# A change to a kernel

A Trainium2 kernel in raw Bass. Each change is traced through the code before it is run; then its result is given, and at the end why.

## The inputs

From the reference program:

~~~python
D_MODEL = 1024
BATCH = 1
SEQ = 256
DEPTH = 2
EPS = 1e-6
ROPE_THETA = 10000.0
D_FF = 2816
GDN_HEADS = 4
GDN_DK = 128
GDN_DV = 128
GDN_CONV = 4
GDN_CHUNK = 64
RET_HEADS = 4
RET_DK = 64
RET_DV = 128
RET_CHUNK = 64
DIL_HEADS = 4
DIL_DH = 128
DIL_PATTERNS = ((128, 1), (512, 4), (2048, 16))
DIFF_HEADS = 4
DIFF_DK = 64
DIFF_DV = 128
Q_BLOCK = 128
GDN_QK_W = GDN_HEADS * GDN_DK
GDN_V_W = GDN_HEADS * GDN_DV
GDN_CONV_W = 2 * GDN_QK_W + GDN_V_W
RET_QK_W = RET_HEADS * RET_DK
RET_V_W = RET_HEADS * RET_DV
IN0_SPLITS = (GDN_CONV_W, GDN_V_W, GDN_HEADS, GDN_HEADS, RET_QK_W, RET_QK_W, RET_V_W, RET_V_W)
IN0_W = sum(IN0_SPLITS)
MIX0_W = GDN_V_W + RET_V_W
DIL_W = DIL_HEADS * DIL_DH
DIFF_QK_W = DIFF_HEADS * 2 * DIFF_DK
DIFF_V_W = DIFF_HEADS * DIFF_DV
IN1_SPLITS = (DIL_W, DIL_W, DIL_W, DIFF_QK_W, DIFF_QK_W, DIFF_V_W)
IN1_W = sum(IN1_SPLITS)
MIX1_W = DIL_W + DIFF_V_W
MEM_LEN = 256
GROUP_WIDTH = D_MODEL // 2
D_MIX = 3 * GROUP_WIDTH
MOBA_HEAD_DIM = 64
def setup_inputs(seed=0):
    out = dict(first_inputs(seed))
    for name, value in second_inputs(seed + 1).items():
        if name != "x":
            out[name + "_2"] = value
    return out
def setup_inputs(seed=0):
    import zlib
    import numpy as np
    out = dict(_drawn_inputs(seed))
    spreads = {}
    factors = {'l0_ffn1_norm': 3.757,
     'l0_gdn_norm': 5.034,
     'l0_ffn2_norm': 6.21,
     'l1_ffn1_norm': 6.699,
     'l1_mix_norm': 3.939,
     'l1_lambda_q1': 5.287,
     'l1_lambda_k1': 7.792,
     'l1_lambda_q2': 4.146,
     'l1_lambda_k2': 7.163,
     'l1_diff_norm': 6.354,
     'l1_ffn2_norm': 8.0,
     'norm_g_2': 4.076,
     'moba_q_norm_2': 8.0,
     'moba_k_norm_2': 8.0,
     'hgrn_lb_logits_2': 3.26,
     'hgrn_o_norm_2': 6.318,
     'mem_norm_g_2': 8.0,
     'mem_q_norm_2': 8.0,
     'mem_k_norm_2': 8.0}
    for name, (base, spread) in spreads.items():
        noise = np.random.default_rng([zlib.crc32(name.encode()), seed]).standard_normal(out[name].shape)
        drawn = base * np.exp(spread * noise) if base else spread * noise
        out[name] = jnp.asarray(drawn.astype(out[name].dtype))
    for name, factor in factors.items():
        out[name] = (out[name] * factor).astype(out[name].dtype)
    return out
~~~

## The kernel

This version passes the check below. Parts that the changes do not touch are left out, as marked.

~~~python
import math
from contextlib import ExitStack
import numpy as np
import concourse.bass as bass
from concourse import mybir
F32 = mybir.dt.float32
F32R = mybir.dt.float32r
I32 = mybir.dt.int32
U32 = mybir.dt.uint32
ALU = mybir.AluOpType
ACT = mybir.ActivationFunctionType
AX = mybir.AxisListType.X
P = 128
SEQ = 256
TILES = SEQ // P
D = 1024
DC = D // P
D_FF = 2816
UPW = 256
UPS = D_FF // UPW
PANEL = DC * UPW
QUARTER = PANEL // 4
SLOTS = 3
# ... lines 24 to 29 left out
COUNTS = [("ffn0", 3 * UPS), ("in0", 14), ("out0", 4), ("ffn1", 3 * UPS), ("ffn2", 3 * UPS),
          ("in1", 12), ("out1", 4), ("ffn3", 3 * UPS), ("mem0", 4), ("in2_0", 20), ("out2_0", 6),
          ("mem1", 4), ("in2_1", 20), ("out2_1", 6)]
BASE = {}
PANELS = 0
for _name, _n in COUNTS:
    BASE[_name] = PANELS
# ... lines 37 to 53 left out
def tables():
    i = np.arange(P)
    part, free = i[:, None], i[None, :]
# ... lines 57 to 122 left out
LATE = {name: (BASE[name] + N_OF[name] + SLOTS - 1, min(BASE[name] + N_OF[name] + SLOTS, PANELS)) for name in DOWNS}
UNCOUNTED = {"out_part", "half", "half_hi", "half_lo", "gate_first", "up_first", "first_hi", "first_lo", "ffn_down", "logs", "split_hi", "split_lo", "ffn", "panel", "load", "store"}
PAIRS = DC // 2
FIRST_SLOT = {"mem0": 0, "pre0": 8, "mem1": 4, "pre1": 0}
# ... lines 127 to 129 left out
def lagged(steps, units):
    return sum(rounds(steps, units), [])
def merge(*chains):
    return [sum((c[i] for c in chains if i < len(c)), []) for i in range(max(map(len, chains)))]
def weave(chain, pieces, places):
    out, rest = [], []
    pieces = sorted(zip(places, range(len(pieces)), pieces))
    for i, r in enumerate(chain):
        out += r + rest
        rest = []
        while pieces and pieces[0][0] <= i:
            out += rest
            first, *rest = pieces.pop(0)[2]
            out.append(first)
# ... lines 144 to 150 stand in the diff
        late = [half_split(s, 1) for s in rest if s[1] in HALVED]
    out[-1] += late
    return out
HALVED = {"split_hi": "half_hi", "split_lo": "half_lo"}
def half_split(step, part):
    e, kind, (n,) = step
    return e, HALVED[kind], (n, part)
NORM_COLS = [("pe", "cn_sum", 1), ("act", "cn_sq", 0), ("act", "cn_rstd", 1), ("dve", "cn_use", 1)]
ATTEND = [("pe", "turn_p", 2), ("pe", "scores", 0), ("pe", "attend", 3), ("act", "p_cols", 2), ("dve", "divide", 1),
# ... lines 160 to 162 left out
ROPE = [("pe", "swap", 0), ("dve", "rope", 0)]
NORM_ROPE = NORM_COLS + [("pe", "swap", 2), ("dve", "rope", 2)]
BESIDE_0 = [0, 0, 1, 2, 2, 4, 5, 6, 7, 8, 9, 11, 13, 15, 17, 19]
BESIDE_1 = [0, 0, 1, 1, 2, 3, 4, 5]
# ... lines 167 to 172 stand in the diff
        out += [("act", "split_hi", (n,)), ("dve", "split_lo", (n,))]
    return out
def square_sums(tag):
# ... lines 176 to 179 left out
    before = RESIDUALS.get(tag)
# ... lines 181 to 188 left out
def mem_turns(a):
    return [("pe", "turn_x", ("mem0", b)) for b in (a, a + 1)] + columns("mem0", a) + columns("mem0", a + 1)
def norm_steps(tag):
    before = RESIDUALS.get(tag, "")
# ... lines 193 to 195 left out
def panel_steps(name, extra=None, start=0, stop=None):
    return sum(panel_list(name, extra, start, stop), [])
def panel_list(name, extra=None, start=0, stop=None):
    all_ = []
    for k in range(start, N_OF[name] if stop is None else stop):
        out = []
# ... lines 202 to 208 stand in the diff
            out += splits(n + SLOTS)[:1 if n + SLOTS == late[0] - 1 else 2]
        out += (extra or {}).get(k, [])
    return all_
def ffn_tail(f, tag):
    b = BASE[f"ffn{f}"]
    out = []
    for p in range(FFN_LOOP, len(FFN_PARTS)):
# ... lines 216 to 218 left out
        if p < len(FFN_PARTS) - 2:
            out += splits(b + p + SLOTS)
        elif p == len(FFN_PARTS) - 2:
            out.append(("act", "split_hi", (b + p + SLOTS,)))
        if FFN_PARTS[p][0] == "both":
            out += norm_pairs(tag, (0,))
        if FFN_PARTS[p] == ("late", 4):
# ... lines 226 to 228 left out
        if FFN_PARTS[p] == ("late", 1) and f == 3:
# ... lines 230 to 281 left out
                     ("pe", "level", r - 2), ("dve", "level_in", r - 2)] if 0 <= v < 8])
    return out + [[("pe", "hgrn_out", (l, g)) for g in (0, 1)]], ahead
def paired_heads(l):
# ... lines 285 to 291 stand in the diff
        if p in (0, 1):
            out[a] += norm("cn_rstd", p)
        if p in (1, 2):
            out[a] += norm("cn_use", p - 1)
        out[b] += pair(p + 1, ("pe", "scores")) if p < 3 else [("pe", "scores", ((f"matt{l}", h),)) for h in (0, 1)]
        out[b] += pair(p, ("pe", "turn_p"), ("dve", "divide"), ("act", "p_cols"))
        out[c] += pair(p, ("pe", "attend"))
    single = lambda h, *steps: [(e, k, ((f"matt{l}", h),)) for e, k in steps if 0 <= h < 4]
    for r in range(4 + 2):
        out[8 + r] += single(r, ("dve", "mask_max"), ("act", "exp")) + single(r - 1, ("dve", "divide"))
        out[8 + r] += (single(r + 1, ("pe", "scores")) if r else []) + single(r - 1, ("pe", "turn_p"), ("act", "p_cols")) + single(r - 2, ("pe", "attend"))
    return out
def last_mixer(l):
# ... lines 305 to 317 left out
        chains += [[[]] * (h + 1) + [[load]]]
    if l:
        chains += [[[]] * (h + 7) + sum(([[("pe", "turn_back", (b,)), ("act", "rows_back", (b,))], []] for b in range(PAIRS)), [])]
    places = [n + r for r in BESIDE_2]
    if l:
        places[:4] = [0, 1, 2, 2]
    panels = panel_list(f"in2_{l}", None, 4)
    panels[-1] = [x for x in panels[-1] if x[1] != "evacuate"]
    out = weave(merge(*chains), halves(panels), places)
    return (out + late_splits(f"in2_{l}") + [("dve", "gate_out", ((f"matt{l}", g),)) for g in (0, 1)]
            + y_splits(l, 8) + y_splits(l, 10))
def late_splits(name):
    n = BASE[name] + N_OF[name]
    return splits(n + 1, n + 2)
def y_splits(l, b):
# ... lines 333 to 337 left out
def mem_norm(l):
    tag = f"mem{l}"
    return [("pool", "load", (tag,))] + row_stats(tag, 0) + row_stats(tag, 1) + \
        [("dve", "scale", (tag, t)) for t in (0, 1)] + [("pe", "turn_x", (tag, b)) for b in range(PAIRS)]
def all_columns(tag):
    return sum((columns(tag, b) for b in range(PAIRS)), [])
def scaled(tag):
    return sum(([("dve", "norm_x", (tag, b))] + columns(tag, b) for b in range(PAIRS)), [])
def order():
# ... lines 347 to 383 left out
    ropes = [[(e, k, (("r128", g),)) for g in pair for e, k, _ in ROPE] for pair in ((0, 2), (1, 3))]
    heads = rounds(SCORES_FIRST, [("dif", h) for h in range(4)] + [("dil", h) for h in range(4)])
    pair = lambda *steps: [(e, k, (("fo", g),)) for e, k in steps for g in (0, 1)]
    norms = [pair(("act", "cn_sq")), pair(("pe", "cn_sum"), ("act", "cn_rstd"), ("dve", "cn_use"))]
# ... lines 388 to 392 left out
    first, *others = panel_list("mem0")
    out += norm_steps("final") + first
    out += [("pe", "norm_sum", ("final",)), ("act", "rstd", ("final",)), others[0][0]]
    out += [(e, k, a) for b in range(PAIRS) for e, k, a in
            (("dve", "final_x", (2 * b,)), ("dve", "final_x", (2 * b + 1,)), ("act", "sq", ("pre0", b)))] + square_sums("pre0")
    out += others[0][1:]
    for l in range(2):
        if l:
            out += [("pe", "norm_sum", ("pre1",)), ("act", "rstd", ("pre1",))] + others[0]
# ... lines 402 to 409 stand in the diff
            beside[1] = beside[1] + [("dve", "angle", ())]
            beside[3] = [("act", "sines", ())]
        out += panel_steps(f"in2_{l}", beside, 0, 4) + [("act", "logs", ())] + last_mixer(l)
        if l == 0:
            turns = [("pe", "turn_x", ("mem1", b)) for b in range(PAIRS)]
            out += panel_steps("out2_0", {1: [("dve", "scale", ("mem1", t)) for t in (0, 1)]}, 0, 4) + turns + all_columns("mem1") + panel_steps("out2_0", None, 4)
            first, *others = panel_list("mem1")
            out += [(e, k, a) for b in range(PAIRS) for e, k, a in (("dve", "residual", ("out2_0", b)), ("act", "sq", ("pre1", b)))]
            out += square_sums("pre1") + late_splits_of("out2_0") + first
# ... lines 419 to 432 left out
def at(engine, kind, *args):
    return COUNT_AT[engine, kind, args]
def build(nc, x_in, mem_in, pos_in, panels, gains, small_in, tab0, tab1, tab2, tab3, out):
    with ExitStack() as ctx:
        def sb(name, shape, dt=F32):
            return ctx.enter_context(nc.sbuf_tensor(name, shape, dt))
        def sem(name):
            return ctx.enter_context(nc.semaphore(name))
        raw = sb("raw", [P, SLOTS, PANEL])
# ... lines 442 to 445 left out
        act_hi, act_lo = act_two[:, :, 0], act_two[:, :, 1]
        g_two = sb("g_two", [P, 4, 2, SEQ], F32R)
        pair = sb("pair", [P, 2048])
# ... lines 449 to 458 left out
        work = sb("work", [P, WORK])
        ps = ctx.enter_context(nc.psum_tensor("ps", [P, 8, 512], F32))
# ... lines 461 to 547 left out
        r_c, ab_s = stat[:, 102:104], stat[:, 104:120]
        zero4 = stat[:, 97:98]
        lbd, lbn, lbl = stat[:, 4:12], stat[:, 12:20], stat[:, 20:28]
        done = {e: sem(f"{e}_done") for e in ("pe", "act", "dve", "pool")}
        pe_done, act_done, dve_done, pool_done = (done[e] for e in ("pe", "act", "dve", "pool"))
        act_chain, dve_chain = sem("act_chain"), sem("dve_chain")
        panel_loaded = [sem(f"panel_loaded_{i}") for i in range(SLOTS)]
        panel_hi, panel_lo, panel_used = sem("panel_hi"), sem("panel_lo"), sem("panel_used")
        gate_added, gate_scaled = sem("gate_added"), sem("gate_scaled")
        silu_done, silu_scaled, up_added = sem("silu_done"), sem("silu_scaled"), sem("up_added")
        gate_read, gate_hi, gate_ready = sem("gate_read"), sem("gate_hi"), sem("gate_ready")
        first_hi, first_lo = sem("first_hi"), sem("first_lo")
        upper_hi = sem("upper_hi")
        upper_order = [a[0] for e, k, a in ORDER if (e, k) == ("act", "half_hi") and a[1] == 0]
        x_loaded = [sem(f"x_loaded_{b}") for b in range(PAIRS)]
        first_loaded = [[sem(f"first_loaded_{n}_{b}") for b in range(PAIRS - 1)] + [panel_loaded[n]] for n in (0, 1)]
        loads = ["gains", "const"] + [a[0] for e, k, a in ORDER if k == "load"]
# ... lines 565 to 570 stand in the diff
        for g in range(2):
            ropes["r64", g] = (rqk[:, 2 * g:2 * g + 2], tab(1, "swap64"), tab(1, "cos64"), tab(1, "sin64"), 3 - g, evac("in0", 11))
        for g in range(4):
            ropes["r128", g] = (cqk[:, 2 * g:2 * g + 2], tab(2, "swap128"), tab(2, "cos128"), tab(2, "sin128"), 6 + g // 2,
                                evac("in1", 4 + g))
            ropes["r64b", g] = (dqk[:, 2 * g:2 * g + 2], tab(2, "swap64"), tab(2, "cos64"), tab(2, "sin64"), 6 + g // 2,
                                evac("in1", g))
# ... lines 578 to 581 left out
        rope_index = {a[0]: i for i, a in enumerate(rope_list)}
        def bank_of(name, k):
            return 4 + (BASE[name] + k) % 2
# ... lines 585 to 622 left out
        att_list = [a[0] for e, k, a in ORDER if k == "scores"]
        att_index = {u: i for i, u in enumerate(att_list)}
# ... lines 625 to 630 left out
        def score_bank(unit, m, back=False):
# ... lines 632 to 634 left out
                return 1 if two(unit) or (i and two(att_list[i - 1])) else 2
            return m if two(unit) else i % 2
        def spans(full):
            return [(0, 256), (256, 512)] if full else [(0, 128), (128, 384)]
# ... lines 639 to 645 stand in the diff
            dest["in0", 8 + k] = (blocks(rg, k), "cols", ACT.Copy)
            dest["in0", 10 + k] = (blocks(rqk, k), "cols", ACT.Copy)
            dest["in0", 12 + k] = (rows(rv, k), "rows", ACT.Copy)
            dest["in1", 8 + k] = (rows(dv, k), "rows", ACT.Copy)
            dest["in1", 10 + k] = (rows(cv, k), "rows", ACT.Copy)
            for l in range(2):
                dest[f"in2_{l}", k] = (blocks(fh, k), "cols", ACT.Copy)
                dest[f"in2_{l}", 2 + k] = (blocks(qh, k), "cols", ACT.Silu)
                dest[f"in2_{l}", 4 + k] = (rows(ih, k), "rows", ACT.Copy)
                dest[f"in2_{l}", 16 + k] = (blocks(qm, k), "cols", ACT.Copy)
                dest[f"in2_{l}", 18 + k] = (rows(mo_v, k), "rows", ACT.Copy)
                dest[f"mem{l}", k] = (blocks(km, k), "cols", ACT.Copy)
                dest[f"mem{l}", 2 + k] = (rows(vm, k), "rows", ACT.Copy)
# ... lines 659 to 665 left out
                dest[f"in2_{l}", 10 + k] = (blocks(z2, k), "cols", ACT.Copy)
        def sum_bank(tag):
            return 0 if tag in ("ffn0", "ffn3") else 7
        def part_of(n):
# ... lines 670 to 676 stand in the diff
            a = 8 + 2 * i if i < 2 else 4
            return act_two[:, a:a + 2] if i in (0, 1, UPS - 1) else g_two[:, 2 * (i % 2):2 * (i % 2) + 2]
        def blocks_again(k):
            return g_two[:, 0:4] if k == 2 else act_two[:, 8:12]
        def g_of(i):
            return g_kept[:, i - 2] if 2 <= i < 8 else pair[:, 1024:1536]
# ... lines 683 to 688 left out
        def slot_of(tag, c):
            return (c + 4) % DC if tag == "ffn1" else (FIRST_SLOT.get(tag, 0) + c) % 12
        def turned(tag, b):
            if tag == "mem0":
                return ps[:, b]
            return ps[:, (0 if tag == "ffn0" else 4) + b]
        def rows_of(tag):
            return mem0_rows if tag == "mem0" else xn_rows
# ... lines 697 to 726 left out
        def out_block(l, b):
            first = (FIRST_SLOT[f"pre{l}"] + (b if b < 4 else b - 4)) % 12
# ... lines 729 to 737 left out
        def load_quarter(engine, n, b):
            c = slice(QUARTER * b, QUARTER * b + QUARTER)
            engine.dma_start(raw[:, n, c], panels[n][:, c]).then_inc(first_loaded[n][b], 16)
        @block.sync
        def _(sp):
            sp.dma_start(const[:], tab0).then_inc(loaded["const"], 16)
            sp.dma_start(gain_rows, gains).then_inc(loaded["gains"], 16)
            for b in range(PAIRS):
                c = slice(SEQ * b, SEQ * b + SEQ)
                sp.dma_start(xn_rows[:, :, c], x_in[:, :, c]).then_inc(x_loaded[b], 16)
                load_quarter(sp, 0, b)
            for b in range(PAIRS):
                load_quarter(sp, 1, b)
            def load_panel(n):
                if n >= SLOTS:
                    sp.wait_ge(panel_lo, n - SLOTS + 1)
                s, (kind, i, b) = n % SLOTS, part_of(n)
                if kind in ("early", "late"):
                    a = 0 if kind == "early" else D // 2
                    for m in range(2):
# ... lines 758 to 763 stand in the diff
                        source = b + (n - b + 2) % 4
                    if b in (BASE["in2_0"], BASE["in2_1"]) and n - b < 4:
                        source = b + (n - b + 2) % 4
                    sp.dma_start(raw[:, s], panels[source]).then_inc(panel_loaded[s], 16)
# ... lines 768 to 770 left out
        def _(pool):
            def load(tag):
                if tag == "tab1":
                    pool.wait_ge(panel_used, 2)
                if tag in last_use:
                    pool.wait_ge(done[last_use[tag][0]], at(*last_use[tag]))
                to, of_ = places[tag]
                pool.dma_start(to, of_).then_inc(loaded[tag], 16)
# ... lines 779 to 792 left out
            def add(tag, b):
# ... lines 794 to 796 left out
                nc.gpsimd.tensor_tensor(pair[:, 0:512], pair[:, 0:512], pair[:, 512 * b:512 * b + 512], ALU.add).then_inc(pool_done, 1)
# ... lines 798 to 805 left out
        def _(pe):
            def three(o, l, r, start, stop, shared=False):
                pe.matmul(o, l[0], r[0], start=start, stop=False, skip_group_check=shared)
                pe.matmul(o, l[0], r[1], start=False, stop=False, skip_group_check=shared)
                return pe.matmul(o, l[1], r[0], start=False, stop=stop, skip_group_check=shared)
            def weight(slot, c, a, n, width):
                return [w[:, slot, c * width + a:c * width + a + n] for w in (w_hi, w_lo)]
            def product(slot, bank, form, half, c, first, shared, slots=range(DC)):
                o = ps[:, bank, SEQ * half:SEQ * (half + 1)]
                a = slots[c]
                if form == "cols":
                    l = weight(slot, c, P * half, P, UPW)
                    r = [act_hi[:, a, :], act_lo[:, a, :]]
                else:
                    l = [act_hi[:, a, P * half:P * half + P], act_lo[:, a, P * half:P * half + P]]
                    r = weight(slot, c, 0, UPW, UPW)
                return three(o, l, r, first, c == DC - 1, shared)
            def up(slot, bank, form, n, j=None, step=0, parts=(0, 1), slots=range(DC)):
                pe.wait_ge(panel_lo, of(j, n + 1, step))
# ... lines 825 to 830 stand in the diff
                pe.wait_ge(panel_lo, n + 1)
                if tag.startswith("mem"):
                    pe.wait_ge(dve_done, at("dve", "x_lo", tag, 7 if tag == "mem0" else 3))
                for c in range(DC):
                    pe.wait_ge(dve_done, at("dve", "x_lo", tag, c))
                    for half in (0, 1):
                        ins = product(slot, bank, form, half, c, c == 0 and half == 0, True, [slot_of(tag, i) for i in range(DC)])
                ins.then_inc(panel_used, 1)
            def up_two(slot, bank, n, j=None, step=0, slots=range(DC), tag=None, columns=range(DC)):
                if n > 1:
                    pe.wait_ge(panel_lo, of(j, n + 1, step))
                for c in columns:
                    if n < 2 and c % 2 == 0:
                        pe.wait_ge(first_lo if c < DC - 2 else panel_lo, 3 * n + c // 2 + 1 if c < DC - 2 else n + 1)
                    if tag:
                        pe.wait_ge(dve_done, at("dve", "x_lo", tag, c))
                    w = [weight(slot, c, P * half, P, UPW) for half in (0, 1)]
                    for half in (0, 1):
                        pe.matmul(grid(ps[:, bank + half], 2), w[half][0], act_two[:, slots[c]], start=c == 0, stop=False)
                    for half in (0, 1):
                        ins = pe.matmul(ps[:, bank + half, 0:SEQ], w[half][1], act_hi[:, slots[c]], start=False, stop=c == DC - 1)
                if columns[-1] == DC - 1:
                    ins.then_inc(panel_used, 1)
            def down(slot, parts, first, last, n, bank=0, pieces=range(DC)):
                pe.wait_ge(panel_lo, n + 1)
# ... lines 856 to 862 left out
                if pieces[-1] == DC - 1:
                    ins.then_inc(panel_used, 1)
            def down_rows(slot, parts, first, last, n):
                pe.wait_ge(panel_lo, n + 1)
# ... lines 867 to 874 left out
                ins.then_inc(panel_used, 1)
# ... lines 876 to 897 left out
            def ffn(f):
                b, c = BASE[f"ffn{f}"], f * UPS
                for p in range(2, FFN_LOOP):
# ... lines 901 to 910 left out
                    else:
                        if (f, i) == (0, 0):
                            pe.wait_ge(dve_done, at("dve", "keep_x", PAIRS - 1))
                        pe.wait_ge(panel_lo, b + p + 1)
                        pe.wait_ge(gate_ready, c + 2 * i + 2)
                        down_half(f, p, 0, [blocks_of(2 * i), blocks_of(2 * i + 1)], range(4), i == 0, False).then_inc(panel_used, 1)
# ... lines 917 to 919 left out
            def ffn_down(f, p):
                kind, i = FFN_PARTS[p]
                c = f * UPS
                pe.wait_ge(panel_lo, BASE[f"ffn{f}"] + p + 1)
                if kind == "both":
                    pe.wait_ge(gate_ready, c + UPS)
                    down_half(f, p, 0, [blocks_of(UPS - 1)], (0, 2), False, True)
                    down_half(f, p, 1, [blocks_of(UPS - 1)], (1, 3), False, False).then_inc(panel_used, 1)
                else:
# ... lines 929 to 932 left out
                    down_half(f, p, 1, g, range(4), i == 0, p == len(FFN_PARTS) - 1).then_inc(panel_used, 1)
            def panel(name, k, parts=(0, 1), pieces=range(DC)):
                n = BASE[name] + k
                if name.startswith("out"):
# ... lines 937 to 944 left out
                    else:
                        b = ((2 * k + 8) % 12 + FIRST_SLOT["pre" + name[-1]]) % 12
                    parts = (act_hi[:, b:b + 2], act_lo[:, b:b + 2])
                    if name == "out2_1":
                        down_rows(n % SLOTS, parts, k == 0, k == N_OF[name] - 1, n)
                    else:
                        down(n % SLOTS, parts, k == 0, k == N_OF[name] - 1, n, 2 if name == "out0" else 0, pieces)
                else:
# ... lines 953 to 958 stand in the diff
                    elif name.startswith("in2"):
                        pe.wait_ge(act_done, at("act", "evacuate", "mem" + name[-1], k + 2))
                    if k:
                        up(n % SLOTS, bank_of(name, k), dest[name, k][1], n, parts=parts, slots=[slot_of(tag, i) for i in range(DC)])
                    else:
                        up_by_column(n % SLOTS, bank_of(name, k), dest[name, k][1], n, tag)
            def half_panel(name, k, half):
                panel(name, k, (half,))
            def out_part(name, k, a, b):
                panel(name, k, pieces=range(a, b))
            def turn_gains():
# ... lines 970 to 972 left out
                for c in range(DC):
                    ins = pe.transpose(ps[:, 7, n * c:n * c + n], gain_rows[:, P * c:P * c + P], ident[0:n, 0:n])
                ins.then_inc(pe_done, 1)
            def turn_x(tag, b):
                if tag == "ffn0":
                    pe.wait_ge(x_loaded[b], 16)
                else:
                    pe.wait_ge(dve_done, at("dve", "scale", tag, 1))
# ... lines 981 to 999 left out
            def norm_sum(tag):
# ... lines 1001 to 1005 left out
                pe.matmul(o, cst("ones"), pair[:, SEQ:2 * SEQ], start=False, stop=True).then_inc(pe_done, 1)
# ... lines 1007 to 1011 left out
            def ab_mm():
# ... lines 1013 to 1015 left out
                pe.wait_ge(panel_lo, n + 1)
# ... lines 1017 to 1021 left out
                used.then_inc(panel_used, 1)
# ... lines 1023 to 1122 left out
            def ret_out(h):
                pe.wait_ge(dve_done, at("dve", "ret_decay", h))
                pe.wait_ge(act_done, at("act", "evacuate", "in0", 13))
                weighted(ps[:, 4 + h // 2, SEQ * (h % 2):SEQ * (h % 2) + SEQ], rv[:, 0, P * h:P * h + P], rv[:, 1, P * h:P * h + P],
                         ret_p[h][:, 0:SEQ], ret_p[h][:, SEQ:384]).then_inc(pe_done, 1)
            def swap(unit):
                values, matrix, _, _, bank, ready = ropes[unit]
                pe.wait_ge(done[ready[0]], at(*ready))
# ... lines 1131 to 1140 left out
            def cn_sum(unit):
                src, ones, _, _, _, _, _, bank, _ = norms[unit]
                pe.wait_ge(act_done, at("act", "cn_sq", unit))
# ... lines 1144 to 1147 left out
                if unit[0][:2] == "sq":
                    pe.wait_ge(act_done, at("act", "evacuate", "in2_" + unit[0][2], 18 + unit[1]))
                pe.matmul(ps[:, bank], ones, sq[norm_index[unit] % 2], start=True, stop=True).then_inc(pe_done, 1)
            def scores(unit):
                maps, _, _, full, _, _, _, ready = atts[unit]
                pe.wait_ge(done[ready[0]], at(*ready))
# ... lines 1154 to 1177 left out
                else:
                    ins = pe.transpose(bank[:, SEQ:384], p[:, second + P:second + SEQ], ident)
                ins.then_inc(pe_done, 1)
            def attend(unit):
# ... lines 1182 to 1187 stand in the diff
                    pe.wait_ge(dve_done, at("dve", "cn_use", ("ho" + unit[0][4:], 1)))
                    pe.wait_ge(act_done, at("act", "evacuate", "in2_" + unit[0][4:], 19))
                if unit[0].startswith("matt") and unit[1] % 2 == 0:
                    pe.wait_ge(dve_done, at("dve", "gate_out", ("moba" + unit[0][4:], unit[1] // 2)))
# ... lines 1192 to 1230 left out
        def _(act):
# ... lines 1232 to 1236 left out
            def split_hi(n, j=None, step_=0):
                s = n % SLOTS
                act.wait_ge(panel_loaded[s], 16 * loads_of(n))
                if n >= SLOTS:
                    act.wait_ge(panel_used, of(j, n - SLOTS + 1, step_))
                nc.scalar.activation(w_hi[:, s], raw[:, s], ACT.Copy).then_inc(panel_hi, 1)
            def half_hi(n, part):
                s, h = n % SLOTS, PANEL // 2
                if part == 0:
                    act.wait_ge(panel_loaded[s], 16 * loads_of(n))
                    act.wait_ge(panel_used, n - SLOTS + 1)
                c = slice(h * part, h * part + h)
                nc.scalar.activation(w_hi[:, s, c], raw[:, s, c], ACT.Copy).then_inc(panel_hi if part else upper_hi, 1)
            def first_hi_(n, b):
                c = slice(QUARTER * b, QUARTER * b + QUARTER)
                act.wait_ge(first_loaded[n][b], 16)
                nc.scalar.activation(w_hi[:, n, c], raw[:, n, c], ACT.Copy).then_inc(first_hi if b < PAIRS - 1 else panel_hi, 1)
# ... lines 1254 to 1262 left out
            def again_hi(f, k):
                p = next(p for p, part in enumerate(FFN_PARTS) if AGAIN.get(part) == k)
                act.wait_ge(panel_used, BASE[f"ffn{f}"] + p + 1)
# ... lines 1266 to 1277 left out
            def row_rstd(tag, t):
                step(nc.scalar.activation(rstd[:, t:t + 1], sumsq[:, 2 * t + 1:2 * t + 2], ACT.Ln, bias=half_mean[:, t:t + 1],
                                          scale=1 / D))
                nc.scalar.activation(rstd[:, t:t + 1], rstd[:, t:t + 1], ACT.Exp, scale=-0.5).then_inc(act_done, 1)
            def sq_(tag, b):
                src, (e, *ready) = squared(tag, b)
                act.wait_ge(done[e], at(e, *ready))
                if tag == "ffn0":
                    act.wait_ge(dve_done, at("dve", "x_lo", tag, 2 * b + 1))
                nc.scalar.activation(grid(pair[:, 512 * b:512 * b + 512], 2), src, ACT.Square).then_inc(act_done, 1)
            def rstd_(tag):
                act.wait_ge(pe_done, at("pe", "norm_sum", tag))
                step(nc.scalar.activation(r_b[:], ps[:, sum_bank(tag), 0:SEQ], ACT.Ln, bias=cst("eps"), scale=1 / D))
                nc.scalar.activation(r_b[:], r_b[:], ACT.Exp, scale=-0.5).then_inc(act_done, 1)
            def x_hi(tag, c):
                src, (e, *ready) = column_of(tag, c)
                act.wait_ge(done[e], at(e, *ready))
                if tag == "ffn0":
                    act.wait_ge(dve_done, at("dve", "gain_cols"))
                if tag == "mem0":
                    act.wait_ge(panel_used, BASE["ffn3"] + (FFN_LOOP if c < 4 else FFN_LOOP + 2))
                if tag == "mem1":
                    act.wait_ge(panel_used, BASE["out2_0"] + (2 if c < 4 else 4))
                if tag == "pre0" and c >= 4:
                    act.wait_ge(panel_used, BASE["mem0"] + N_OF["mem0"])
                if tag == "pre1":
                    act.wait_ge(panel_used, BASE["out2_0"] + N_OF["out2_0"] if c < 4 else BASE["mem1"] + N_OF["mem1"])
                nc.scalar.activation(act_hi[:, slot_of(tag, c)], src, ACT.Copy, scale=gain_col(tag, c)).then_inc(act_done, 1)
            def rows_back(b):
                act.wait_ge(pe_done, at("pe", "turn_back", b))
                act.wait_ge(pe_done, at("pe", "hgrn_out", 1, 1))
# ... lines 1309 to 1323 stand in the diff
                e, *ready = evac(name, k)
                act.wait_ge(done[e], at(e, *ready))
                for z in (z0, rg) if name == "in0" else (z2[:, 0:4], z2[:, 4:8], z2[:, 8:12]):
                    ins = nc.scalar.activation(z, z, ACT.Silu)
                ins.then_inc(act_done, 1)
            def tap(p):
                act.wait_ge(pool_done, at("pool", "zero"))
                act.wait_ge(loaded["small"], 16)
                act.wait_ge(dve_done, at("dve", "evacuate", "in0", p))
                for i in range(2):
                    b = 2 * p + i
                    ins = nc.scalar.activation(conv_out(b), raw_qkv[:, b, 4:260], ACT.Copy, scale=sm("conv", 4 * b + 3))
# ... lines 1336 to 1343 left out
            def ab_exp():
                act.wait_ge(dve_done, at("dve", "ab_scale"))
                nc.scalar.activation(grid(b_exp, 2), grid(ab_s, 2)[:, :, 0:4], ACT.Exp, scale=-1.0).then_inc(act_done, 1)
# ... lines 1347 to 1361 left out
            def copy_back(to, bank, n=4):
                return nc.scalar.activation(to, grid(ps[:, bank], n), ACT.Copy).then_inc(act_done, 1)
# ... lines 1364 to 1387 left out
            def cn_sq(unit):
                src, *_, ready = norms[unit]
                act.wait_ge(done[ready[0]], at(*ready))
# ... lines 1391 to 1393 left out
                nc.scalar.activation(grid(sq[norm_index[unit] % 2], 2), src, ACT.Square).then_inc(act_done, 1)
            def cn_rstd(unit):
                _, _, inv, _, _, _, _, bank, _ = norms[unit]
                i = norm_index[unit]
                act.wait_ge(pe_done, at("pe", "cn_sum", unit))
# ... lines 1399 to 1401 left out
                nc.scalar.activation(rs[i % 2], rs[i % 2], ACT.Exp, scale=-0.5).then_inc(act_done, 1)
# ... lines 1403 to 1421 left out
            def y_hi(l, b):
                act.wait_ge(dve_done, at("dve", "gate_out", (f"moba{l}" if b < 4 else f"matt{l}", b // 2 % 4)))
                act.wait_ge(panel_used, BASE[f"in2_{l}"] + N_OF[f"in2_{l}"])
                nc.scalar.activation(act_hi[:, out_block(l, b)], z2[:, b:b + 2], ACT.Copy).then_inc(act_done, 1)
# ... lines 1426 to 1458 left out
        def _(dve):
# ... lines 1460 to 1472 left out
            def half_lo(n, part):
# ... lines 1474 to 1480 left out
                if part:
                    ins.then_inc(panel_lo, 1)
            def first_lo_(n, b):
# ... lines 1484 to 1488 left out
                tt(w_lo[:, n, c], raw[:, n, c], w_hi[:, n, c].bitcast(F32), ALU.subtract).then_inc(first_lo if b < PAIRS - 1 else panel_lo, 1)
            def split_lo(n, j=None, step_=0):
                s = n % SLOTS
                dve.wait_ge(panel_hi, of(j, n + 1, step_))
                tt(w_lo[:, s], raw[:, s], w_hi[:, s].bitcast(F32), ALU.subtract).then_inc(panel_lo, 1)
            def ffn(f):
                b, c = BASE[f"ffn{f}"], f * UPS
                for p in range(FFN_LOOP):
                    kind, i = FFN_PARTS[p]
                    if kind == "gate":
                        a = gate_bank(f, i)
                        dve.wait_ge(panel_used, b + p + 1)
# ... lines 1501 to 1508 left out
                    elif kind == "up":
                        a = up_bank(f, i)
                        dve.wait_ge(panel_used, b + p + 1)
# ... lines 1512 to 1538 left out
            def residual(name, b):
                if b < PAIRS - 1:
                    dve.wait_ge(bank_ready, 3 * DOWNS.index(name) + b + 1)
                else:
                    dve.wait_ge(panel_used, BASE[name] + N_OF[name])
# ... lines 1544 to 1549 left out
            def last_rows(t, half):
                if (t, half) != (TILES - 1, 1):
                    dve.wait_ge(bank_ready, 3 * DOWNS.index("out2_1") + 2 * t + half + 1)
                else:
                    dve.wait_ge(panel_used, BASE["out2_1"] + N_OF["out2_1"])
                c = slice(512 * half, 512 * half + 512)
                finish(tt(x_rows[:, t, c], ps[:, 2 * t + half], x_rows[:, t, c], ALU.add))
            def scale(tag, t):
                dve.wait_ge(act_done, at("act", "row_rstd", "mem0", t))
# ... lines 1559 to 1575 left out
            def x_lo(tag, c):
                src, _ = column_of(tag, c)
# ... lines 1578 to 1580 left out
            def evacuate(name, k):
                to, _, _ = dest[name, k]
                dve.wait_ge(panel_used, BASE[name] + k + 1)
# ... lines 1584 to 1682 left out
            def cn_use(unit):
                src, _, _, k, to, gate, b, _, _ = norms[unit]
# ... lines 1685 to 1693 left out
            def gate_out(unit):
                gate, bank, last = gates[unit]
                dve.wait_ge(pe_done, at("pe", "attend", last))
                src = grid(ps[:, bank], 2)
# ... lines 1698 to 1705 left out
            def mask_max(unit):
                maps, _, _, full, mask, _, k, _ = atts[unit]
                i = att_index[unit]
                dve.wait_ge(pe_done, at("pe", "scores", unit))
                if i >= 2:
                    dve.wait_ge(pe_done, at("pe", "turn_p", att_list[i - 2]))
                for m in range(len(maps)):
                    for q, (a, b) in enumerate(spans(full)):
                        to, s = probs[:, i % 2, m, a:b], ps[:, score_bank(unit, m), a:b]
# ... lines 1715 to 1764 left out
            def f_abs(l):
                dve.wait_ge(act_done, at("act", "evacuate", f"in2_{l}", 1))
# ... lines 1767 to 1800 left out
            def gap_f(l, v):
                if v >= 2:
                    dve.wait_ge(pool_done, at("pool", "k_level", l, v - 2))
                to = dec_f[v % 2]
# ... lines 1805 to 1840 left out
def kernel(**inputs):
# ... lines 1842 to 1864 left out
    panels = np.stack(stream)
# ... lines 1866 to 1898 left out
~~~

## The check

Each version is built for the chip and then run in the instruction-level simulator with its race detector on. The run must end, and the outputs must be finite and agree with the reference within bounds. A version can fail by a data race, a semaphore race, a deadlock, NaN or inf, wrong values, a read of memory that it has not written, or a refusal by the build. The simulator fills memory that was never written with NaN and refuses most reads of bytes that still belong to an earlier tile.

## Change 1, to the kernel above

~~~diff
--- before.py
+++ after.py
@@ -144,7 +144,7 @@
     return out + rest + sum((p[2] for p in pieces), [])
 def halves(panels):
     out, late = [], []
-    panels = panels[:-2] + [[x for x in p[:2] if x[1] in ("panel", "evacuate")] for p in panels[-2:]]
+    panels = panels[:-2] + [[x for x in p if x[1] in ("panel", "evacuate")] for p in panels[-2:]]
     for (_, _, args), *rest in panels:
         now = [half_split(s, 0) if s[1] in HALVED else s for s in rest]
         out += [[("pe", "half", (*args, 0)), *late], [("pe", "half", (*args, 1)), *now]]
@@ -167,6 +167,9 @@
 BESIDE_2 = [-13, -13, -12, -12, -11, -11, -10, -10, -9, -9, -8, -8, -7, -7, -6, -6, -5, -5, -4, -4, -3, -3, -2, -2,
             -1, 0, 1, 2, 3, 4, 5, 6]
 EVACUATED_BY_DVE = {("in0", k) for k in range(12)}
+WIDE = [("in0", 12), ("in1", 8), ("in1", 10), ("mem0", 2), ("in2_0", 4), ("in2_0", 18), ("mem1", 2), ("in2_1", 4), ("in2_1", 18)]
+def wide_of(name, k):
+    return next(((i, k - first) for i, (m, first) in enumerate(WIDE) if m == name and first <= k < first + 2), None)
 def late_splits_of(before):
     out = [("dve", "split_lo", (LATE[before][0] - 1,))]
     for n in range(*LATE[before]):
@@ -202,7 +205,10 @@
         all_.append(out)
         n = BASE[name] + k
         out.append(("pe", "panel", (name, k)))
-        if not name.startswith("out"):
+        wide = wide_of(name, k)
+        if wide:
+            out += [("act", "evacuate", (name, k - 1)), ("act", "evacuate", (name, k))][:2 * wide[1]]
+        elif not name.startswith("out"):
             out.append(("dve" if (name, k) in EVACUATED_BY_DVE else "act", "evacuate", (name, k)))
         late = LATE.get(name, (0, 0))
         if n + SLOTS < PANELS and not late[0] <= n + SLOTS < late[1]:
@@ -285,7 +291,7 @@
     out = [[] for _ in range(16)]
     pair = lambda p, *steps: [(e, k, ((f"moba{l}", h),)) for e, k in steps for h in (2 * p, 2 * p + 1)]
     norm = lambda kind, *groups: [("pe" if kind == "cn_sum" else "dve" if kind == "cn_use" else "act", kind, ((f"sq{l}", g),)) for g in groups]
-    out[0] += pair(0, ("pe", "scores")) + [("act", "evacuate", (f"in2_{l}", 19))] + norm("cn_sq", 0, 1) + norm("cn_sum", 0, 1)
+    out[0] += pair(0, ("pe", "scores")) + [("act", "evacuate", (f"in2_{l}", 18)), ("act", "evacuate", (f"in2_{l}", 19))] + norm("cn_sq", 0, 1) + norm("cn_sum", 0, 1)
     for p in range(4):
         a, b, c = 2 * p, 2 * p + 1, 2 * p + 2
         out[a] += pair(p, ("dve", "mask_max"), ("act", "exp"))
@@ -402,8 +408,8 @@
         out += others[1]
         if not l:
             out += [("pe", "norm_sum", ("pre0",)), ("act", "rstd", ("pre0",))]
-        product, evacuate, *late = others[2]
-        out += [product] + scaled(f"pre{l}") + [evacuate] + late
+        product, *late = others[2]
+        out += [product] + scaled(f"pre{l}") + late
         square, total = [[(e, k, ((f"sk{l}", g),)) for g in (0, 1)] for e, k in (("act", "cn_sq"), ("pe", "cn_sum"))]
         beside = {0: square[:1], 1: total[:1] + square[1:], 2: total[1:] + [("dve", "f_abs", (l,))], 3: []}
         if l == 0:
@@ -565,6 +571,7 @@
         loaded = {n: sem(f"loaded_{n}") for n in loads}
         stored = sem("stored")
         bank_ready = sem("bank_ready")
+        wide_ready = sem("wide_ready")
         def evac(name, k):
             return ("dve" if (name, k) in EVACUATED_BY_DVE else "act", "evacuate", name, k)
         ropes = {}
@@ -639,7 +646,7 @@
         dest = {}
         for k in range(6):
             dest["in0", k] = (raw_qkv[:, 2 * k:2 * k + 2, 4:260], "cols", ACT.Copy)
-        rows = lambda r, k: r[:, :, UPW * k:UPW * (k + 1)]
+        rows = lambda r, k: r[:, k]
         blocks = lambda r, k: r[:, 2 * k:2 * k + 2]
         for k in range(2):
             dest["in0", 6 + k] = (blocks(z0, k), "cols", ACT.Copy)
@@ -670,7 +677,10 @@
             name = next(m for m, k in COUNTS if BASE[m] <= n < BASE[m] + k)
             return (*FFN_PARTS[n - BASE[name]], BASE[name]) if name.startswith("ffn") else (None, 0, BASE[name])
         def loads_of(n):
-            return sum(2 if part_of(m)[0] in ("early", "late") else 1 for m in range(n % SLOTS, n + 1, SLOTS))
+            return sum(2 if part_of(m)[0] in ("early", "late") or wide_panel(m) else 1 for m in range(n % SLOTS, n + 1, SLOTS))
+        def wide_panel(n):
+            name = next(m for m, k in COUNTS if BASE[m] <= n < BASE[m] + k)
+            return wide_of(name, n - BASE[name])
         def gate_bank(f, i):
             return 0 if f in (1, 2) and i == 0 else 4
         def blocks_of(i):
@@ -758,6 +768,12 @@
                         to = raw[:, s, 1024 * m:1024 * m + 1024].rearrange("p (c d) -> p c d", c=2)
                         low = panels[b + 6 * i + 3 * m + 4].rearrange("p (c d) -> p c d", c=2)
                         sp.dma_start(to, low[:, :, a:a + D // 2]).then_inc(panel_loaded[s], 16)
+                elif wide_panel(n):
+                    part = wide_panel(n)[1]
+                    for m in range(2):
+                        to = raw[:, s].rearrange("p (c m d) -> p c m d", c=4, m=2)[:, :, m]
+                        of_ = panels[n - part + m].rearrange("p (c d) -> p c d", c=DC)[:, 4 * part:4 * part + 4]
+                        sp.dma_start(to, of_).then_inc(panel_loaded[s], 16)
                 else:
                     source = {"gate": b + 3 * i - 1 if i else b, "up": b + 3 * i if i else b + 1, "both": b + 3 * UPS - 1, None: n}[kind]
                     if b == BASE["out0"]:
@@ -825,6 +841,21 @@
                 for half in parts:
                     for c in range(DC):
                         ins = product(slot, bank, form, half, c, c == 0, False, slots)
+                if parts[-1] == 1:
+                    ins.then_inc(panel_used, 1)
+            def up_wide(slot, name, k, n, parts, slots):
+                pe.wait_ge(panel_lo, n + 1)
+                part = wide_of(name, k)[1]
+                for t in parts:
+                    if not part:
+                        e, *read = evac(name, k - 2 + t)
+                        pe.wait_ge(done[e], at(e, *read))
+                    for c in range(4):
+                        a = slots[4 * part + c]
+                        l = [act_hi[:, a, P * t:P * t + P], act_lo[:, a, P * t:P * t + P]]
+                        ins = three(ps[:, bank_of(name, k - part + t)], l, weight(slot, c, 0, 512, 512), part == 0 and c == 0, part == 1 and c == 3)
+                    if part and t == 0:
+                        ins.then_inc(wide_ready, 1)
                 if parts[-1] == 1:
                     ins.then_inc(panel_used, 1)
             def up_by_column(slot, bank, form, n, tag):
@@ -953,6 +984,9 @@
                     if (name, k) in (("in0", 0), ("in0", 1), ("in1", 0), ("in1", 1), ("mem0", 0), ("mem0", 1)):
                         pe.wait_ge(dve_done, at("dve", "residual", {"in0": "ffn0", "in1": "ffn2", "mem0": "ffn3"}[name], 2))
                     tag = {"in0": "mix0", "in1": "mix1", "in2_0": "pre0", "in2_1": "pre1"}.get(name, name)
+                    if wide_of(name, k):
+                        up_wide(n % SLOTS, name, k, n, parts, [slot_of(tag, i) for i in range(DC)])
+                        return
                     if k >= 2:
                         e, *read = evac(name, k - 2)
                         pe.wait_ge(done[e], at(e, *read))
@@ -1182,6 +1216,8 @@
                 _, v, o, full, *_ = atts[unit]
                 i = att_index[unit]
                 pe.wait_ge(act_done, at("act", "p_cols", unit))
+                if unit == ("dif", 0):
+                    pe.wait_ge(act_done, at("act", "evacuate", "in1", 9))
                 if unit in (("dil", 0), ("dil", 2)):
                     pe.wait_ge(act_done, at("act", "evacuate", "in1", 11))
                 if unit[0].startswith("moba") and unit[1] == 0:
@@ -1309,15 +1345,20 @@
                 nc.scalar.activation(x_rows[:, :, SEQ * b:SEQ * b + SEQ], grid(ps[:, back_bank(b)], 2), ACT.Copy).then_inc(act_done, 1)
             def evacuate(name, k):
                 to, form, func = dest[name, k]
-                act.wait_ge(panel_used, BASE[name] + k + 1)
+                wide = wide_of(name, k)
+                if wide and wide[1] == 0:
+                    act.wait_ge(wide_ready, wide[0] + 1)
+                else:
+                    act.wait_ge(panel_used, BASE[name] + k + 1)
                 if name.startswith("in2") and k >= 16:
                     act.wait_ge(dve_done, at("dve", "gap_f" if k < 18 else "q_level", int(name[4]), 7))
                 src = grid(ps[:, bank_of(name, k)], 2)
+                if wide:
+                    src = ps[:, bank_of(name, k)]
                 if form == "rows" and name in ("in0", "in1"):
                     act.wait_ge(dve_done, at("dve", "rstd_cols", "mix" + name[2]))
-                    for t in range(TILES):
-                        ins = nc.scalar.activation(to[:, t], src[:, t], func, scale=r_c[:, t:t + 1])
-                    ins.then_inc(act_done, 1)
+                    t = wide[1]
+                    nc.scalar.activation(to, src, func, scale=r_c[:, t:t + 1]).then_inc(act_done, 1)
                 else:
                     nc.scalar.activation(to, src, func).then_inc(act_done, 1)
             def silu(name, k):
~~~

### Trace

1. The hunks in order.
 - `halves`: the filter on the last two pieces now scans all of `p`, not `p[:2]`.
 - `WIDE`, `wide_of`: nine panel pairs, each numbered i with part 0 or 1.
 - `panel_list`: part 0 emits no evacuate, part 1 emits both.
 - `paired_heads`: evacuate 18 joins 19 in `out[0]`.
 - mem/pre: `product, *late = others[2]`.
 - New semaphore `wide_ready`.
 - `rows` becomes `r[:, k]`.
 - `loads_of` counts 2 for a wide panel.
 - `load_panel`: two DMAs per wide panel.
 - `up_wide` uses banks 4 and 5, N=512. `panel` dispatches to it and returns.
 - `attend`: ("dif",0) waits for in1 evacuate 9.
 - `evacuate`: new wait, source and scale for wide panels.

2. Layout of the loaded bytes. For part 0 of in0 (n = BASE+12), m=0 takes `panels[n]`, chunks 0..3, and m=1 takes `panels[n+1]`, the same chunks. The view `p (c m d)` with c=4, m=2, d=256 puts chunk c at 512c+256m. Part 1 (n = BASE+13) uses `n - part + m`, so the same two sources, chunks 4..7. `weight(slot, c, 0, 512, 512)` reads 512c..512c+511, ending at 2048 = PANEL. Each side is a [128, 4, 256] pattern with contiguous 256-element runs. Does the printed `source` permutation matter? The in2 one covers n-b<4 only, while wide in2 panels are 4, 5, 18, 19, and the wide branch never reaches it. Bytes agree.

3. Load counts. The two DMAs each add 16 to `panel_loaded[s]`, and `loads_of` adds 2 for the same n, through the same `wide_of`. A pair such as (0, 0) is a non-empty tuple and therefore true, so index 0 is not lost. Could a later load on that slot fill the count early? `sp.wait_ge(panel_lo, n - SLOTS + 1)` holds it until the slot's earlier panel is split, and `split_lo` is behind `split_hi`, which waited for the full total. No two panels of one slot are in flight, and a full total means all the DMAs landed, the condition the Trainium skill gives for DMA semaphores.

4. Matmul arithmetic. For t=0, part 0: c=0 has start, c=1..3 accumulate into `bank_of(name, k+0)`; t=1 does the same in the other bank. Part 1, slots 4..7, uses `k - 1 + t`, the same two banks, with stop at c=3. Output [128, 512] fp32 is exactly one 2 KiB bank. The Trainium skill's PSUM page says `first_mm` clears the whole bank on the written quadrants; the two open groups have different banks, so neither clears the other. Every row tile t sees all 8 chunks.

5. PSUM reuse. in0: part 0 waits `evac(name, k - 2 + t)`: 10 for t=0, 11 for t=1; both DVE, equal parity with 12 and 13. in1 10 waits for 8 and 9. mem 2 waits for 0 and 1. in2 18 waits for 16 and 17. The ordinary panel 6 after in2 4/5 waits for 4, panel 7 for 5. in2 panels 0 and 1 wait for mem evacuates 2 and 3. The early `return` skips only the `if k >= 2` wait, replaced here, and an `elif` for k<2.

6. Semaphore values. With `parts=(0,)`, part 1 raises `wide_ready` on its last t=0 matmul and leaves `panel_used`; with `(1,)` it raises `panel_used`. Unhalved, each rises once. Nine pairs execute in the order of WIDE, which follows COUNTS: in0, in1 8, in1 10, mem0, in2_0 4 and 18, mem1, in2_1 4 and 18. So `wide[0] + 1` names the right increment. Part 1 evacuates on `panel_used` BASE+k+1, as before.

7. Evacuation. Part 0 reads bank A while PE still writes bank B for t=1; different banks do not collide. The destination `r[:, k]` with k = 0/1 is row tile k, 512 columns, against a 512-column source; rv is read as `rv[:, 0, P*h...]` for four heads, so 512 wide. The scale `r_c[:, t:t + 1]` uses t = part, the tile index. One `act_done` per step on both branches.

8. Readers of the changed destinations. Formerly an evacuate filled half the heads for both tiles; now each fills one tile for all heads. `ret_out` waits for in0 13. ("dif",0) gains in1 9, and later dif heads follow it on PE. ("dil",0) waits for 11. moba head 0 waits for 19. vm: PE passed mem 2 and 3 at in2 panels 0 and 1. Is ih covered? Its readers in the hgrn chain are left out; whether they wait for evacuate 5 cannot be read here.

9. Does holding evacuate k-1 until after part 1 make a cycle? in1, apparently woven by the eight `BESIDE_1` places (the call is left out): panel 8 at 0,0, panel 9 at 1,1, evacuates 8 and 9 after round 2, then panel 10 at 2 and 3. Panel 10 waits for 8 and 9, already queued on ACT. An attend of dif 0 waiting for 9 needs only halves of panel 9 queued earlier on PE. For the last two pieces `halves` now keeps [panel] and [panel, evacuate 10, evacuate 11]; `p[:2]` would have lost one, and `p` does not.

10. in2 tail. `panels[-1]` drops both evacuates, and `out[0]` emits 18 then 19. half(18,1) waits for 17, queued before half(18,0). `cn_sum` of sq waits for 18+g and follows both in that round. Evacuate 18 still waits for `q_level` 7. No printed line waits for 18 earlier.

11. mem tail. others[2] is [panel 3, evacuate 2, evacuate 3, splits]; `scaled` comes between product and those. `x_hi` for pre0, c≥4, waits `panel_used` BASE+4, which PE reaches without evacuates 2 or 3. Then ACT evacuates and in2 panel 0 proceeds. No cycle.

12. Panel splits. `halves` keeps only the panel and evacuate steps of panels 12 and 13, so no split 15 stands before panel 13; the split of 15 comes later and waits for `panel_used` 13 in in0's numbering, raised by part 0 itself. Part 1 needs only its own `panel_lo`. The supply chain does not depend on the delayed evacuate.

13. Weighing: no printed line breaks. The riskiest new access is the V reads of the first differential head, now spanning two evacuates; `act.evacuate in1 9` in `attend` closes it. What remains open is unprinted: the ih readers' waits. The forecast is a pass.

Verdict before the run: it passes the check (chance of passing: 83 in 100).

### Result

The version passed the check. It also gave the right result on a Trainium2 chip.

## Why change 1 passed

A near version failed with a data race:

~~~text
RaceCondition: Single-core race (core 0)
READ(work) without proper synchronization with prior op WRITE(work) which is Activation instruction #375, but this READ is only synchronized with Activation instructions through #374.
Prior Instruction I-11650 : ACT Activation wait:S[dve_done]>=143 out=[dt.float32@work_set+3584:[[15408, 128], [1, 512]]] in=[dt.float32@ps_set+2048:[[4096, 128], [1, 512]], 0, dt.float32@stat_set+103:[[120, 128], [1, 1]], 0] func=ActivationFunctionType.Copy  update:S[act_done]++1
[cut]
~~~

From that version to this one:

~~~diff
--- before.py
+++ after.py
@@ -292,5 +292,5 @@
     pair = lambda p, *steps: [(e, k, ((f"moba{l}", h),)) for e, k in steps for h in (2 * p, 2 * p + 1)]
     norm = lambda kind, *groups: [("pe" if kind == "cn_sum" else "dve" if kind == "cn_use" else "act", kind, ((f"sq{l}", g),)) for g in groups]
-    out[0] += pair(0, ("pe", "scores")) + [("act", "evacuate", (f"in2_{l}", 19))] + norm("cn_sq", 0, 1) + norm("cn_sum", 0, 1)
+    out[0] += pair(0, ("pe", "scores")) + [("act", "evacuate", (f"in2_{l}", 18)), ("act", "evacuate", (f"in2_{l}", 19))] + norm("cn_sq", 0, 1) + norm("cn_sum", 0, 1)
     for p in range(4):
         a, b, c = 2 * p, 2 * p + 1, 2 * p + 2
@@ -329,5 +329,5 @@
         places[:4] = [0, 1, 2, 2]
     panels = panel_list(f"in2_{l}", None, 4)
-    panels[-1].remove(("act", "evacuate", (f"in2_{l}", 19)))
+    panels[-1] = [x for x in panels[-1] if x[1] != "evacuate"]
     out = weave(merge(*chains), halves(panels), places)
     return (out + late_splits(f"in2_{l}") + [("dve", "gate_out", ((f"matt{l}", g),)) for g in (0, 1)]
@@ -1217,4 +1217,6 @@
                 i = att_index[unit]
                 pe.wait_ge(act_done, at("act", "p_cols", unit))
+                if unit == ("dif", 0):
+                    pe.wait_ge(act_done, at("act", "evacuate", "in1", 9))
                 if unit in (("dil", 0), ("dil", 2)):
                     pe.wait_ge(act_done, at("act", "evacuate", "in1", 11))
~~~

The riskiest place is the V operand of the first differential head. Before, `rows` gave `r[:, :, UPW * k:UPW * (k + 1)]`: each evacuation filled 256 columns, two heads, of both row tiles, so head 0 needed in1 8 alone. With `r[:, k]` it needs 8 and 9.

`panel_list` emits 8 and 9 together after part 1, and `weave` puts them behind the round following their piece. Nothing guarantees that the old wait on `p_cols` covers 9. The line that does is `pe.wait_ge(act_done, at("act", "evacuate", "in1", 9))` under `if unit == ("dif", 0)`.

In the near version the unprotected write is Activation #375: 512 columns into work, from ps element 2048 (bank 4), scaled by stat column 103, which is `r_c[:, 1:2]`. So it is a part 1 evacuation of in0 or in1: 13, 9 or 11, all in bank 4. `ret_out` already waits for 13 and the dil heads for 11, so 9 is left. The reader is cut from the message; likely it is the attend of ("dif", 0), covered only through #374.

The rule is in the message: a read must be synchronized with Activation instructions through the write itself, here #375. The evacuate 18 hunks do not fit, as in2 takes no `r_c` scale.

The trace in hindsight. Step 8 decided it: the destinations now hold one tile for all heads, and ("dif",0) gains in1 9; step 13 named that access and its line as the riskiest, which the near version's race bears out. 

Step 8 left the ih readers open, because the hgrn chain is not printed; the simulator pass shows no race there. Step 9 rested on the left-out call that weaves in1; the run ended, so no cycle arose. The chip run gave the right result.

To carry over. When an evacuation changes from some columns of all row tiles to all columns of one tile, recheck each reader's wait: the first head now needs the last evacuation of the pair, which a wait on an earlier step of that engine need not cover.
